# A change to a kernel

A Trainium2 kernel in raw Bass. Each change is traced through the code before it is run; then its result is given, and at the end why.

## The inputs

From the reference program:

~~~python
D_MODEL = 1024
BATCH = 1
SEQ = 256
DEPTH = 4
N_MIXERS = 3
EXPAND = 2
D_INNER = EXPAND * D_MODEL
CONF_KERNEL = 31
SHORT_KERNEL = 3
FOX_HEADS = 16
FOX_HEAD_DIM = D_INNER // FOX_HEADS
Q_BLOCK = 128
NORM_EPS = 1e-6
N_A = (DEPTH + 2) // 3
N_B = (DEPTH + 1) // 3
N_C = DEPTH // 3
DEPTH_2 = 1
HEAD_DIM = 64
REL_BUCKETS = 32
REL_MAX_DIST = 2048
A_HEADS = 8
A_IDX_HEADS = 4
A_IDX_DIM = 64
A_TOPK_MAX = 256
B_HEADS = 8
B_KV_HEADS = 2
B_GROUP = B_HEADS // B_KV_HEADS
B_CMP_LEN = 32
B_CMP_STRIDE = 16
B_SEL_LEN = 64
B_SEL_TOPK_MAX = 16
B_WINDOW = 512
B_Q_BLOCK = 64
C_GROUPS = ((128, 1), (512, 4), (2048, 16))
C_HEADS_PER_GROUP = 4
C_HEADS = C_HEADS_PER_GROUP * len(C_GROUPS)
C_PAD = 2048
REL_HEADS = A_HEADS + B_HEADS + C_HEADS
D_FF = ((8 * D_MODEL + 3 * 256 - 1) // (3 * 256)) * 256
IN_TOTAL = sum(IN_SIZES)
_gather_rows = jax.vmap(lambda a, i: a[i])
_drawn_inputs = setup_inputs
def setup_inputs(seed=0):
    out = dict(first_inputs(seed))
    for name, value in second_inputs(seed + 1).items():
        if name != "x":
            out[name + "_2"] = value
    return out
def setup_inputs(seed=0):
    import zlib
    import numpy as np
    out = dict(_drawn_inputs(seed))
    spreads = {}
    factors = {'a_conv_b': 3.17,
     'a_ln_b': 5.69,
     'b_q_norm': 3.242,
     'b_k_norm': 3.532,
     'qk_norm_g_2': 2.785}
    for name, (base, spread) in spreads.items():
        noise = np.random.default_rng([zlib.crc32(name.encode()), seed]).standard_normal(out[name].shape)
        drawn = base * np.exp(spread * noise) if base else spread * noise
        out[name] = jnp.asarray(drawn.astype(out[name].dtype))
    for name, factor in factors.items():
        out[name] = (out[name] * factor).astype(out[name].dtype)
    return out
~~~

## The kernel

This version passes the check below. Parts that the changes do not touch are left out, as marked.

~~~python
from contextlib import ExitStack
import numpy as np
import concourse.bass as bass
from concourse import mybir
F32 = mybir.dt.float32
F32R = mybir.dt.float32r
ALU = mybir.AluOpType
ACT = mybir.ActivationFunctionType
AX = mybir.AxisListType.X
P = 128
S = 256
TB = S // P
D = 1024
KD = D // P
E = 2048
KE = E // P
# ... lines 17 to 20 left out
TAPS_POOL = TAPS - TAPS_DVE
SHORT = 3
FH = 16
FD = E // FH
# ... lines 25 to 27 left out
NCMP = (S - 32) // 16 + 1
# ... lines 29 to 34 left out
HALVES = 4
HALF = KD * P
UNIT = KD * 2 * P
TABLE = 384
COPIES = 16
ROWS_APART = P // COPIES
HEADS2 = A_H + B_H + C_H
C_ID, C_ONE, C_B64, C_E1, C_E2 = 0, 128, 256, 384, 384 + 31
C_MASK = C_E2 + 62
C_CMP = C_MASK + S
C_END = C_CMP + 2 * NCMP
# ... lines 46 to 51 left out
def constants():
# ... lines 53 to 61 left out
    for tb in range(TB):
        end = 16 * np.arange(NCMP)[None, :] + 31
# ... lines 64 to 66 left out
        for half in range(2):
# ... lines 68 to 78 left out
def program(nc, t, out):
    ctx = ExitStack()
    with ctx:
        place = [(nc.sbuf_base + 31) // 32 * 32]
        def sb(name, cols, rows=P, dt=F32):
# ... lines 84 to 86 left out
        def over(name, at, tiles):
            return nc.alloc_sbuf_tensor_at(name, [P, tiles * S], F32R, offset=at)[:, :].rearrange("p (k t) -> p k t", t=S)
        def sem(name):
            return ctx.enter_context(nc.semaphore(name))
        cst = sb("cst", C_END)
        ident = cst[:, C_ID:C_ID + P]
        ones = cst[:, C_ONE:C_ONE + P]
        blk64 = cst[:, C_B64:C_B64 + P]
        xT = sb("xT", KD * S)[:, :].rearrange("p (k t) -> p k t", t=S)
# ... lines 96 to 101 stand in the diff
        whi = sb("whi", HALVES * HALF, dt=F32R)
        wlo = sb("wlo", HALVES * HALF, dt=F32R)
        at_wide = place[0]
        wide = sb("wide", 38 * S)
        yb = wide[:, 0:KE * S].rearrange("p (k t) -> p k t", t=S)
        zb = wide[:, KE * S:38 * S].rearrange("p (k t) -> p k t", t=S)
        T = wide[:, 0:HEADS2 * S].rearrange("p (h s) -> p h s", s=S)
        oT = wide[:, HEADS2 * S:38 * S].rearrange("p (k t) -> p k t", t=S)
        at_qk = place[0]
        qk = sb("qk", 16 * 2 * S)[:, :].rearrange("p (g a t) -> p g a t", a=2, t=S)
        qk_tiles = qk.rearrange("p g a t -> p (g a) t")
        at_vb = place[0]
        vb_flat = sb("vb", TB * E)
        vb = vb_flat[:, :].rearrange("p (b n) -> p b n", b=TB)
        y_hi = over("y_hi", at_wide, KE)
# ... lines 117 to 122 stand in the diff
            if i < 20:
                return wide[:, (8 + i) * S:(10 + i) * S].rearrange("p (k t) -> p k t", t=S)
            return qk_tiles[:, i - 4:i - 2, :]
        cols = sb("cols", 88 + 96 + 48)
        convw = sb("convw", 2 * TAPS * KE)
        taps = convw[:, :].rearrange("p (j k c) -> p j k c", j=2, k=TAPS)
        small = sb("small", 256)
        s_r = over("s_r", place[0], 18).rearrange("p k t -> p (k t)")
        scratch = sb("scratch", 4608)
# ... lines 132 to 143 left out
        PT = scratch[:, 2304:2304 + 6 * 384].rearrange("p (r w) -> p r w", w=384)
        bank = [ctx.enter_context(nc.psum_tensor(f"bank{i}", [P, 512], F32)) for i in range(8)]
# ... lines 146 to 151 left out
        FQ, FK, QK2, POS, ROWB, ROWC = 48, 49, 50, 56, 88, 88 + 96
        def short_w(k, c):
            return cols[:, ROWC + k * KE + c:ROWC + k * KE + c + 1]
        eps = small[:, 0:1]
        gq = small[:, 1:6]
# ... lines 157 to 166 left out
        half_done = sem("half_done")
# ... lines 168 to 170 left out
        y_raw = sem("y_raw")
        y_hid = sem("y_hid")
        y_split = sem("y_split")
# ... lines 174 to 187 left out
        std_done = sem("std_done")
# ... lines 189 to 193 left out
        def wait(eng, s, value):
            if value > 0:
                eng.wait_ge(s, value)
        def chain(dve, ins):
            steps[0] += 1
            ins.then_inc(step, 1)
            dve.wait_ge(step, steps[0])
        units = []
        def unit_in(w, segments, dve=False, plain=False):
            parts, at = [], 0
            for c0, n in segments:
                parts.append((KD, at, n, w[:, c0:c0 + n].rearrange("(k p) n -> p k n", p=P)))
                at += n
            units.append((at, parts))
            cut(len(units) - 1, True, dve, plain)
            return len(units) - 1
        def unit_out(w, k0, nk, d, dve=True):
            src = w[k0 * P:(k0 + nk) * P, d * P:(d + 1) * P].rearrange("(k p) n -> p k n", p=P)
# ... lines 212 to 217 stand in the diff
            return ring[:, at:at + nk * w].rearrange("p (k n) -> p k n", n=w)
        halves = []
# ... lines 220 to 233 stand in the diff
                if not plain:
                    splits.append(len(halves) - 1)
                n_hi.append(len(splits))
        def hs(u):
            return range(first_half[u], first_half[u + 1] if u + 1 < len(first_half) else len(halves))
        def last(u):
            return hs(u)[-1]
        def is_split(h):
            return n_hi[h] > (n_hi[h - 1] if h else 0)
        def ahead(u):
            q = n_hi[last(u)] - is_split(last(u)) + HALVES - 1
            plain = [v for v in range(u, len(units)) if not is_split(last(v))][:1]
            hs_ = [h for h in splits[:q + 1] if not plain or halves[h][0] < plain[0] + RING]
            return hs_[-1] if hs_ else -1
        def piece(buf, h):
            _, _, k, n, _ = halves[h]
            n = P if n == FH else n
            at = ((n_hi[h] - 1) % HALVES) * HALF
            return buf[:, at:at + k * n].rearrange("p (k n) -> p k n", n=n)
        def landed(eng, u):
            before = sum(len(units[v][1]) for v in range(u % RING, u + 1, RING))
            eng.wait_ge(unit_loaded[u % RING], 16 * before)
        def n_dve(h):
            return sum(halves[i][4] for i in splits[:n_hi[h]])
        def split_ready(pe, h):
            pe.wait_ge(hi_done, n_hi[h])
            if halves[h][4]:
                pe.wait_ge(lo_dve, n_dve(h))
            else:
                pe.wait_ge(lo_pool, n_hi[h] - n_dve(h))
        hi_at, dve_at, pool_at = [0], [0], [0]
        def hi_to(act, h_last):
            while hi_at[0] <= min(h_last, len(halves) - 1):
                h = hi_at[0]
                hi_at[0] += 1
                if not is_split(h):
                    continue
                u, src, k, n, _ = halves[h]
                landed(act, u)
                q = n_hi[h] - 1
                if q >= HALVES:
                    act.wait_ge(half_done, splits[q - HALVES] + 1)
                nc.scalar.copy(piece(whi, h)[:, :, 0:n], src).then_inc(hi_done, 1)
# ... lines 277 to 285 left out
        def lo_dve_to(dve, h_last):
            lo_to(dve, nc.vector, dve_at, True, lo_dve, h_last)
# ... lines 288 to 290 left out
        def group(free):
            groups.append(free)
            return len(groups) - 1
        def take_bank(pe, g):
            if g >= 2:
                wait(pe, *groups[g - 2])
            return bank[g % 2]
        NPH = 6
# ... lines 299 to 316 left out
        def plan_conf(ph, j):
# ... lines 318 to 320 left out
            def z_group(i):
                n["z"].append((group((sz_done, j * 8 + i + 1)), unit_in(w, [(2 * E + i * 2 * P, 2 * P)], True)))
            for c in range(KE):
                n["vg"].append((group((u_done, j * KE + c + 1)), unit_in(w, [(c * P, P), (E + c * P, P)], plain=True)))
                if c % 4 == 3:
                    z_group(c // 4)
            for i in range(4, 8):
                z_group(i)
# ... lines 329 to 355 stand in the diff
        def plan_short(ph):
            w = t["c_w_in"][0]
            n = {"ph": ph, "uc": [], "bz": []}
            for c in range(KE):
                n["uc"].append((group((c_cu, c + 1)), unit_in(w, [(c * P, P), (2 * E + c * P, P)], True)))
                n["bz"].append((group((y_raw, 32 + c + 1)), unit_in(w, [(E + c * P, P), (3 * E + c * P, P)], True)))
# ... lines 362 to 401 left out
            n["out"] = plan_out_ffn(ph, t["w_ffn_out_2"][0], KF, KF // 2)
            return n
        conf0 = plan_conf(0, 0)
        fox = plan_fox(1)
        short = plan_short(2)
        conf1 = plan_conf(3, 1)
# ... lines 408 to 414 stand in the diff
        def rms_act(act, ph):
# ... lines 416 to 429 stand in the diff
            for g in range(0 if ph == 0 else 3, 4):
                rms_sum(pe, ph, g)
        def rms_dve(dve, ph):
            dve.wait_ge(std_done, ph + 1)
            nc.vector.reciprocal(rr[:, 0:S], std[:, 0:S]).then_inc(rr_done, 1)
            dve.wait_ge(rr_done, ph + 1)
            def low(g):
                dve.wait_ge(xh_done, 4 * ph + g + 1)
                nc.vector.tensor_tensor(xl[:, 2 * g:2 * g + 2, :], sqb[:, 2 * g:2 * g + 2, :],
                                        xh[:, 2 * g:2 * g + 2, :].bitcast(F32), ALU.subtract).then_inc(xn_done, 1)
            for k in range(KD):
                nc.vector.scalar_tensor_tensor(sqb[:, k, :], xT[:, k, :], norm_g(GAIN[ph], k), rr[:, 0:S],
                                               ALU.mult, ALU.mult).then_inc(xr_done, 1)
# ... lines 443 to 445 left out
        def products(out, pairs):
            n = len(pairs)
            for i, ((lh, ll), (rh, rl)) in enumerate(pairs):
                nc.tensor.matmul(out, lh, rh, start=(i == 0), stop=False)
                nc.tensor.matmul(out, lh, rl, start=False, stop=False)
                mm = nc.tensor.matmul(out, ll, rh, start=False, stop=(i == n - 1))
            return mm
        def proj_T(pe, g, u, first=False, ph=0):
            b = take_bank(pe, g)
            for a, h in enumerate(hs(u)):
                o = b[:, a * S:(a + 1) * S]
                if is_split(h):
                    split_ready(pe, h)
                    wh, wl = piece(whi, h), piece(wlo, h)
                else:
                    landed(pe, u)
                for k in range(KD):
                    if first and a == 0:
                        pe.wait_ge(xn_done, 4 * ph + k // 2 + 1)
                    if not is_split(h):
                        mm = nc.tensor.matmul(o, halves[h][1][:, k, :], sqb[:, k, :], start=(k == 0), stop=(k == KD - 1))
                        continue
                    nc.tensor.matmul(o, wh[:, k, :], xh[:, k, :], start=(k == 0), stop=False)
                    nc.tensor.matmul(o, wh[:, k, :], xl[:, k, :], start=False, stop=False)
                    mm = nc.tensor.matmul(o, wl[:, k, :], xh[:, k, :], start=False, stop=(k == KD - 1))
                mm.then_inc(half_done, 1)
        def proj_N(pe, g, u):
            b = take_bank(pe, g)
            landed(pe, u)
            w = units[u][0]
            for tb in range(TB):
                for k in range(KD):
# ... lines 478 to 501 stand in the diff
                b = take_bank(pe, g)
                hh = [h for u in us for h in hs(u)]
                k0 = 0
                for h in hh:
                    split_ready(pe, h)
                    wh, wl = piece(whi, h), piece(wlo, h)
                    a, kk = divmod(k0, nk)
                    o = b[:, a * S:(a + 1) * S]
                    for k in range(halves[h][2]):
                        if kk + k not in seen:
                            seen.add(kk + k)
                            pe.wait_ge(ready, base + kk + k + 1)
                        nc.tensor.matmul(o, wh[:, k, :], hi[:, kk + k, :], start=(kk + k == 0), stop=False)
                        nc.tensor.matmul(o, wh[:, k, :], lo[:, kk + k, :], start=False, stop=False)
                        mm = nc.tensor.matmul(o, wl[:, k, :], hi[:, kk + k, :], start=False, stop=(kk + k == nk - 1))
                    k0 += halves[h][2]
                    mm.then_inc(half_done, 1)
        def group_done(eng, u):
            eng.wait_ge(half_done, last(u) + 1)
        def act_ahead(act, u):
            hi_to(act, ahead(u))
        def dve_ahead(dve, u):
            lo_dve_to(dve, ahead(u))
        def out_act(act, n):
            end = n["out"][-1][0]
            for kb, g, u in n["out"]:
                if kb == end and g >= 1:
                    rms_square(act, n["ph"] + 1, g - 1)
                act_ahead(act, u)
        def out_dve(dve, n):
            end = n["out"][-1][0]
            for kb, g, u in n["out"]:
# ... lines 534 to 540 stand in the diff
                act_ahead(act, us[-1])
        def out_dve_ffn(dve, n):
            for i, (g, us) in enumerate(n["out"]):
                dve_ahead(dve, us[-1])
                group_done(dve, us[-1])
                nc.vector.tensor_tensor(xT[:, 2 * i:2 * i + 2, :], bank[g % 2][:, :].rearrange("p (a t) -> p a t", t=S),
                                        xT[:, 2 * i:2 * i + 2, :], ALU.add).then_inc(x_done, 1)
        yr = sb("yr", 3 * S)[:, :].rearrange("p (r t) -> p r t", t=S)
        def y_slot(eng, m):
            wait(eng, y_split, m - 2)
            return yr[:, m % 3, :]
        def y_high(act, m, dst):
            act.wait_ge(y_raw, m + 1)
            nc.scalar.copy(dst, yr[:, m % 3, :]).then_inc(y_hid, 1)
        def y_low(dve, m, hi, dst):
            dve.wait_ge(y_hid, m + 1)
            nc.vector.tensor_tensor(dst, yr[:, m % 3, :], hi.bitcast(F32), ALU.subtract).then_inc(y_split, 1)
        for n_, y0 in ((conf0, 0), (fox, 16), (short, 32), (conf1, 48), (ffn, 64)):
# ... lines 559 to 561 left out
        def conf_z(act, n, i):
# ... lines 563 to 565 left out
            nc.scalar.activation(zb[:, 2 * i:2 * i + 2, :], bank[g % 2][:, :].rearrange("p (a t) -> p a t", t=S),
                                 ACT.Silu).then_inc(sz_done, 1)
        def conf_act(act, n):
# ... lines 569 to 579 left out
            def square(c):
                act.wait_ge(conv_done, j * KE + c + 1)
                wait(act, sqm_done, j * KE + c - 3)
                nc.scalar.activation(sq4[:, c % 4, :], yb[:, c, :], ACT.Square).then_inc(sqd_done, 1)
# ... lines 584 to 659 left out
                nc.gpsimd.tensor_tensor(y_slot(pool, n["y0"] + c), yb[:, c, :], zb[:, c, :], ALU.mult).then_inc(y_raw, 1)
            lo_pool_to(pool, last(n["out"][-1][2]))
        def conf_dve(dve, n):
# ... lines 663 to 681 left out
            for c in range(KE + 1):
                if c < KE:
# ... lines 684 to 686 left out
                    for k in range(TAPS_DVE):
# ... lines 688 to 693 left out
                        if prev[a] is None and a == 1 and c >= 3:
                            ins = nc.vector.scalar_tensor_tensor(to[:, a, :], src, w, shift, ALU.mult, ALU.add)
                        elif prev[a] is None:
                            ins = nc.vector.tensor_scalar(to[:, a, :], src, w, None, ALU.mult)
                        else:
                            dve.wait_ge(step, prev[a])
                            ins = nc.vector.scalar_tensor_tensor(to[:, a, :], src, w, to[:, a, :], ALU.mult, ALU.add)
# ... lines 701 to 790 left out
        def qk_pe(pe, A, j, ready=None):
# ... lines 792 to 812 left out
                    nc.vector.tensor_tensor_reduce(Lb[:, p % 6, c0:c1], bank[2 + p % 2][:, c0:c1], part["bias"](tb), 1.0,
                                                   -3.0e38, ALU.add, ALU.max, mstat[:, r, 3 * tb + i:3 * tb + i + 1])\
# ... lines 815 to 833 left out
        def norm_dve(dve, A, j):
            job = A.jobs[j]
            r = j % 3
            n = len(job["parts"])
            dve.wait_ge(A.exp_done, 2 * A.first[j + 1])
# ... lines 839 to 853 left out
        def tr_pe(pe, A, j):
            for i, part in enumerate(A.jobs[j]["parts"]):
                p = A.first[j] + i
                pe.wait_ge(A.norm_done, 2 * p + 2)
                wait(pe, A.pt_copied, p - 1)
                b = bank[4 + p % 2]
                if part.get("cmp"):
                    for tb in range(TB):
                        mm = nc.tensor.transpose(b[0:NCMP, tb * P:(tb + 1) * P], Lb[:, p % 6, tb * P:tb * P + NCMP], ident)
                else:
                    for m in range(3):
                        mm = nc.tensor.transpose(b[:, m * P:(m + 1) * P], Lb[:, p % 6, m * P:(m + 1) * P], ident)
                mm.then_inc(A.tr_done, 1)
        def pt_act(act, A, j):
            for i, part in enumerate(A.jobs[j]["parts"]):
                p = A.first[j] + i
                act.wait_ge(A.tr_done, p + 1)
                wait(act, A.pv_done, p - 5)
                rows_, w = (NCMP, S) if part.get("cmp") else (P, 3 * P)
                nc.scalar.copy(PT[0:rows_, p % 6, 0:w], bank[4 + p % 2][0:rows_, 0:w]).then_inc(A.pt_copied, 1)
        def pv_pe(pe, A, j):
            job = A.jobs[j]
            tile, half, mw = job["tile"], job["half"], job["width"]
            for s, v in job.get("v_waits", []):
# ... lines 878 to 884 stand in the diff
                pe.wait_ge(A.pt_copied, p + 1)
                if part.get("cmp"):
                    mm = nc.tensor.matmul(o[:, 0:S], part["v"](0), PT[0:NCMP, p % 6, 0:S], start=(i == 0), stop=(i == n - 1))
                else:
                    nc.tensor.matmul(o[:, 0:S], part["v"](0), PT[:, p % 6, 0:S], start=(i == 0), stop=False)
                    mm = nc.tensor.matmul(o[:, P:S], part["v"](1), PT[:, p % 6, S:S + P], start=False, stop=(i == n - 1))
                mm.then_inc(A.pv_done, 1)
        fw = sg[0:FH, :, :]
        ssr = std[0:FH, :]
# ... lines 894 to 900 stand in the diff
        def sel_h(h, n):
            return c_sel[:, h:h + 1].to_broadcast((c_rows, n))
        fox_jobs = []
        for h in range(FH):
            part = {"q": qk[:, h, 0, :], "k": qk[:, h, 1, :],
                    "more": [(lambda tb, h=h: sel_h(h, P), lambda tb: c_neg[:, 0:(tb + 1) * P]),
                             (lambda tb: c_hl[:, tb * P:(tb + 1) * P], lambda tb, h=h: sel_h(h, (tb + 1) * P))],
# ... lines 908 to 917 stand in the diff
            g, u = n["f"]
            act_ahead(act, u)
            group_done(act, u)
            nc.scalar.activation(fw[:, 0, :], bank[g % 2][0:FH, 0:S], ACT.Identity, bias=fb).then_inc(f_e, 1)
            act.wait_ge(f_e, 1)
            nc.scalar.activation(fw[:, 1, :], fw[:, 0, :], ACT.Abs).then_inc(f_e, 1)
            act.wait_ge(f_e, 2)
# ... lines 925 to 956 stand in the diff
                    y_high(act, n["y0"] + j - 3, y_hi[:, j - 3, :])
            for h in (FH - 2, FH - 1):
                y_high(act, n["y0"] + h, y_hi[:, h, :])
            out_act(act, n)
# ... lines 961 to 1044 stand in the diff
        cac = scratch[:, 1800:1800 + 2 * S].rearrange("p (r w) -> p r w", w=S)
        def short_act(act, n):
            rms_act(act, n["ph"])
            for c in range(KE):
                g, u = n["uc"][c]
                act_ahead(act, u)
                group_done(act, u)
                wait(act, c_cu, c - 1)
                nc.scalar.copy(ccg[:, c % 2, :], bank[g % 2][:, S:2 * S]).then_inc(c_cg, 1)
# ... lines 1054 to 1056 left out
                wait(act, y_raw, n["y0"] + c - 1 if c >= 2 else 0)
                nc.scalar.activation(csz[:, c % 2, :], bank[g % 2][:, S:2 * S], ACT.Silu).then_inc(c_sz, 1)
# ... lines 1059 to 1062 left out
        def short_dve(dve, n):
# ... lines 1064 to 1066 left out
            for c in range(KE):
# ... lines 1068 to 1070 left out
                nc.vector.tensor_tensor(cup[:, c % 2, 2:S + 2], bank[g % 2][:, 0:S], ccg[:, c % 2, :], ALU.mult).then_inc(c_cu, 1)
# ... lines 1072 to 1080 left out
                nc.vector.tensor_tensor(y_slot(dve, n["y0"] + c), bank[g % 2][:, 0:S], cac[:, c % 2, :], ALU.mult).then_inc(y_raw, 1)
# ... lines 1082 to 1093 left out
        for i, (kind, g, u) in enumerate(mixers["in"]):
# ... lines 1095 to 1101 left out
        IK, IQ = qk[:, 0, 1, :], qk[:, 1, :, :]
        AQ, BQ, KS, KW, CQ, CK = 2, 4, 6, 7, 8, 11
# ... lines 1104 to 1133 left out
        for hh in range(C_SLOTS):
# ... lines 1135 to 1335 left out
            def scale(m, q, b):
                dve.wait_ge(m_rb, m + 1)
                s0 = RAW_OF[normed[q]]
                gcol = gain[0 if s0 == 0 else AQ if s0 < BQ else BQ if s0 < KS else KS if s0 < CQ else CQ if s0 < CK else CK]
                wd = S if s0 == 0 else 2 * S
                flat = qk[:, s0, :, :].rearrange("p a t -> p (a t)")[:, 0:wd]
                nc.vector.scalar_tensor_tensor(flat, flat, gcol, b[:, 0:wd], ALU.mult, ALU.mult).then_inc(m_n, 1)
# ... lines 1343 to 1390 left out
            def sums(q):
                pe.wait_ge(m_sq, q + 1)
                nc.tensor.matmul(bank[7][0:32, :], cst[:, C_E2 + 30 - 2 * q:C_E2 + 62 - 2 * q], msq[q % 2],
                                 start=(q == 0), stop=(q == NORMED - 1)).then_inc(m_ss, 1)
# ... lines 1395 to 1436 left out
            def spread(m, b):
                wait(pe, m_n, m - 1)
                rows_q = sel_early[:, m * P:(m + 1) * P] if m < len(EARLY) else sel_late[:, (m - len(EARLY)) * P:(m - len(EARLY) + 1) * P]
                nc.tensor.matmul(b[:, :], rows_q, mrr_hi, start=True, stop=False)
                nc.tensor.matmul(b[:, :], rows_q, mrr_lo, start=False, stop=True).then_inc(m_rb, 1)
# ... lines 1442 to 1491 left out
                nc.vector.tensor_tensor(y_slot(dve, n["y0"] + i), bank[g % 2][:, S:2 * S], sg[:, i % 2, :], ALU.mult).then_inc(y_raw, 1)
# ... lines 1493 to 1643 left out
    cst, hot, sel = constants()
# ... lines 1645 to 1652 left out
~~~

## The check

Each version is built for the chip and then run in the instruction-level simulator with its race detector on. The run must end, and the outputs must be finite and agree with the reference within bounds. A version can fail by a data race, a semaphore race, a deadlock, NaN or inf, wrong values, a read of memory that it has not written, or a refusal by the build. The simulator fills memory that was never written with NaN and refuses most reads of bytes that still belong to an earlier tile.

## Change 1, to the kernel above

~~~diff
--- before.py
+++ after.py
@@ -96,6 +96,7 @@
         sqb = sb("sqb", KD * S)[:, :].rearrange("p (k t) -> p k t", t=S)
         xh = sb("xh", KD * S, dt=F32R)[:, :].rearrange("p (k t) -> p k t", t=S)
         xl = sb("xl", KD * S, dt=F32R)[:, :].rearrange("p (k t) -> p k t", t=S)
+        at_std = place[0]
         std = sb("std", 2 * S)
         rr = sb("rr", 2 * S)
         ring = sb("ring", RING * UNIT)
@@ -117,6 +118,7 @@
         y_lo = over("y_lo", at_wide + 4 * KE * S, KF)
         h_lo = over("h_lo", at_qk, KF)
         m_hl = over("m_hl", at_vb, 2 * KD)
+        std_r = over("std_r", at_std, 2).rearrange("p k t -> p (k t)")
         def mixt(i):
             if i < 8:
                 return sqb[:, i:i + 2, :]
@@ -212,6 +214,11 @@
             units.append((P, [(nk, 0, P, src)]))
             cut(len(units) - 1, False, dve)
             return len(units) - 1
+        def unit_rows(w, k0, nk, c0, width, per):
+            src = w[k0 * P:(k0 + nk) * P, c0:c0 + width].rearrange("(k p) n -> p k n", p=P)
+            units.append((width, [(nk, 0, width, src)]))
+            cut(len(units) - 1, False, True, rows_of=per)
+            return len(units) - 1
         def raw(u, nk):
             w = units[u][0]
             at = (u % RING) * UNIT
@@ -220,14 +227,14 @@
         splits = []
         n_hi = []
         first_half = []
-        def cut(u, by_columns, dve, plain=False):
+        def cut(u, by_columns, dve, plain=False, rows_of=None):
             first_half.append(len(halves))
             w, nk = units[u][0], units[u][1][0][0]
             src = raw(u, nk)
             if by_columns:
                 pieces = [(src[:, :, c:min(c + P, w)], nk, min(P, w - c)) for c in range(0, w, P)]
             else:
-                per = -(-nk // -(-nk // KD))
+                per = rows_of or -(-nk // -(-nk // KD))
                 pieces = [(src[:, k:min(k + per, nk), :], min(per, nk - k), w) for k in range(0, nk, per)]
             for i, (ap, k, n) in enumerate(pieces):
                 halves.append((u, ap, k, n, dve and len(halves) % 2 == 0))
@@ -329,27 +336,21 @@
             n["out"] = plan_out(t["a_w_out"][j], KE)
             return n
         f_raw, f_sq, f_ss, f_std, f_rr = sem("f_raw"), sem("f_sq"), sem("f_ss"), sem("f_std"), sem("f_rr")
-        f_rb, f_n, f_c, f_v, f_z, f_e = sem("f_rb"), sem("f_n"), sem("f_c"), sem("f_v"), sem("f_z"), sem("f_e")
+        f_rb, f_n, f_c, f_e = sem("f_rb"), sem("f_n"), sem("f_c"), sem("f_e")
+        f_bk, f_ev = sem("f_bk"), sem("f_ev")
+        FOX_PAIRS = [("z", 0), ("v", 0), ("v", 1), ("z", 1), ("v", 2), ("z", 2), ("v", 3), ("z", 3)]
+        def evicted(kind, h):
+            return (f_ev, 2 * FOX_PAIRS.index((kind, h // 4)) + 2)
         def plan_fox(ph):
             w = t["b_w_in"][0]
             n = {"ph": ph}
             n["f"] = (group((f_e, 1)), unit_in(w, [(4 * E, FH)], True))
-            n["qk"] = [(group((f_raw, i + 1)), unit_in(w, [(i % 2 * E + i // 2 * 2 * P, 2 * P)], True)) for i in range(FH)]
-            n["z"], n["v"], n["rb"], n["at"] = [], [], [], {}
-            for j in range(-2, FH):
-                if j == 0:
-                    n["rb"] += [group((f_n, 2 * i + 2)) for i in range(2)]
-                if 0 <= j < FH - 2:
-                    n["rb"].append(group((f_n, 2 * j + 6)))
-                if j < 0 or (j >= 3 and j % 2 == 1 and len(n["z"]) < 8):
-                    i = len(n["z"])
-                    n["z"].append((group((f_z, i + 1)), unit_in(w, [(3 * E + i * 2 * P, 2 * P)], True)))
-                    n["at"][j] = ("z", i)
-                elif j % 2 == 0:
-                    i = len(n["v"])
-                    n["v"].append((group((f_v, i + 1)), unit_in(w, [(2 * E + i * 2 * P, 2 * P)], plain=True)))
-                    n["at"][j] = ("v", i)
-            assert len(n["z"]) == len(n["v"]) == 8 and len(n["rb"]) == FH
+            n["qk"] = [[unit_rows(w, 2 * i, 2, (G % 2) * E + G // 2 * 8 * P, 8 * P, 1) for i in range(4)] for G in range(4)]
+            n["slots"] = []
+            for s, (kind, i) in enumerate(FOX_PAIRS):
+                c0 = (3 if kind == "z" else 2) * E + i * 4 * P
+                n["slots"] += [(kind, i, s, a, unit_rows(w, 4 * a, 4, c0, 4 * P, 2)) for a in range(2)]
+            n["obank"] = (0, 1, 2, 3)
             n["out"] = plan_out(t["b_w_out"][0], KE)
             return n
         c_cg, c_cu, c_sz = sem("c_cg"), sem("c_cu"), sem("c_sz")
@@ -408,7 +409,7 @@
         mixers = plan_mixers(4)
         ffn = plan_ffn(5)
         GAIN = [0, 2, 3, 1, 4, 5]
-        rms_bank = bank[2]
+        rms_bank = [bank[7 if ph == 2 else 2] for ph in range(NPH)]
         def rms_square(act, ph, g):
             act.wait_ge(x_done, 4 * ph + g + 1)
             nc.scalar.activation(sqb[:, 2 * g:2 * g + 2, :], xT[:, 2 * g:2 * g + 2, :], ACT.Square).then_inc(sq_done, 1)
@@ -416,14 +417,14 @@
             for g in range(0 if ph == 0 else 3, 4):
                 rms_square(act, ph, g)
             act.wait_ge(ss_done, ph + 1)
-            nc.scalar.activation(std[:, 0:S], rms_bank[:, 0:S], ACT.Sqrt, scale=1.0 / D, bias=eps).then_inc(std_done, 1)
+            nc.scalar.activation(std[:, 0:S], rms_bank[ph][:, 0:S], ACT.Sqrt, scale=1.0 / D, bias=eps).then_inc(std_done, 1)
             for g in range(4):
                 act.wait_ge(xr_done, KD * ph + 2 * g + 2)
                 nc.scalar.copy(xh[:, 2 * g:2 * g + 2, :], sqb[:, 2 * g:2 * g + 2, :]).then_inc(xh_done, 1)
         def rms_sum(pe, ph, g):
             pe.wait_ge(sq_done, 4 * ph + g + 1)
             for k in (2 * g, 2 * g + 1):
-                mm = nc.tensor.matmul(rms_bank[:, 0:S], ones, sqb[:, k, :], start=(k == 0), stop=(k == KD - 1))
+                mm = nc.tensor.matmul(rms_bank[ph][:, 0:S], ones, sqb[:, k, :], start=(k == 0), stop=(k == KD - 1))
             if g == 3:
                 mm.then_inc(ss_done, 1)
         def rms_pe(pe, ph):
@@ -478,24 +479,29 @@
                     mm = nc.tensor.matmul(b[:, tb * S:tb * S + w], sqb[:, k, tb * P:(tb + 1) * P], raw(u, KD)[:, k, :],
                                           start=(k == 0), stop=(k == KD - 1))
             mm.then_inc(half_done, len(hs(u)))
-        def out_pe(pe, n, hi, lo, nk, ready, base=0):
-            for kb, g, u in n["out"]:
-                b = bank[4 + g]
-                for a, h in enumerate(hs(u)):
-                    o = b[:, a * S:(a + 1) * S]
-                    split_ready(pe, h)
-                    wh, wl = piece(whi, h), piece(wlo, h)
-                    for k in range(KD):
-                        kk = kb * KD + k
-                        if g == 0 and a == 0:
-                            pe.wait_ge(ready, base + kk + 1)
-                        first, end = kk == 0 and a == 0, kk == nk - 1
-                        nc.tensor.matmul(o, wh[:, k, :], hi[:, kk, :], start=first, stop=False, skip_group_check=True)
-                        nc.tensor.matmul(o, wh[:, k, :], lo[:, kk, :], start=False, stop=False, skip_group_check=True)
-                        mm = nc.tensor.matmul(o, wl[:, k, :], hi[:, kk, :], start=False, stop=end, skip_group_check=True)
-                    mm.then_inc(half_done, 1)
-                if kb == nk // KD - 1 and g >= 1:
-                    rms_sum(pe, n["ph"] + 1, g - 1)
+        def out_pe(pe, n, hi, lo, nk, ready, base=0, at=0):
+            for i in range(at, len(n["out"])):
+                out_unit(pe, n, i, hi, lo, nk, ready, base)
+        def out_bank(n, g):
+            return bank[n.get("obank", (4, 5, 6, 7))[g]]
+        def out_unit(pe, n, i, hi, lo, nk, ready, base):
+            kb, g, u = n["out"][i]
+            b = out_bank(n, g)
+            for a, h in enumerate(hs(u)):
+                o = b[:, a * S:(a + 1) * S]
+                split_ready(pe, h)
+                wh, wl = piece(whi, h), piece(wlo, h)
+                for k in range(KD):
+                    kk = kb * KD + k
+                    if g == 0 and a == 0:
+                        pe.wait_ge(ready, base + kk + 1)
+                    first, end = kk == 0 and a == 0, kk == nk - 1
+                    nc.tensor.matmul(o, wh[:, k, :], hi[:, kk, :], start=first, stop=False, skip_group_check=True)
+                    nc.tensor.matmul(o, wh[:, k, :], lo[:, kk, :], start=False, stop=False, skip_group_check=True)
+                    mm = nc.tensor.matmul(o, wl[:, k, :], hi[:, kk, :], start=False, stop=end, skip_group_check=True)
+                mm.then_inc(half_done, 1)
+            if kb == nk // KD - 1 and g >= 1:
+                rms_sum(pe, n["ph"] + 1, g - 1)
         def out_pe_ffn(pe, n, hi, lo, nk, ready, base):
             seen = set()
             for g, us in n["out"]:
@@ -534,7 +540,7 @@
                 dve_ahead(dve, u)
                 if kb == end:
                     group_done(dve, u)
-                    nc.vector.tensor_tensor(xT[:, 2 * g:2 * g + 2, :], bank[4 + g][:, :].rearrange("p (a t) -> p a t", t=S),
+                    nc.vector.tensor_tensor(xT[:, 2 * g:2 * g + 2, :], out_bank(n, g)[:, :].rearrange("p (a t) -> p a t", t=S),
                                             xT[:, 2 * g:2 * g + 2, :], ALU.add).then_inc(x_done, 1)
         def out_act_ffn(act, n):
             for g, us in n["out"]:
@@ -878,7 +884,7 @@
                 pe.wait_ge(s, v)
             if half == 0:
                 wait(pe, A.o_done, A.o_base + tile - 1 if tile >= 2 else 0)
-            o = bank[6 + tile % 2][64 * half:64 * half + mw, :]
+            o = job["o"] if "o" in job else bank[6 + tile % 2][64 * half:64 * half + mw, :]
             n = len(job["parts"])
             for i, part in enumerate(job["parts"]):
                 p = A.first[j] + i
@@ -894,7 +900,7 @@
         c_rows = 32 + FH
         c_sel = y_lo[0:c_rows, 16, 0:FH]
         c_hl, c_neg = y_lo[0:c_rows, 17, :], y_lo[0:c_rows, 18, :]
-        rr_hl = y_lo[0:c_rows, 19:21, :].rearrange("p a t -> p (a t)")
+        rr_hl = [y_lo[0:c_rows, 19:21, :].rearrange("p a t -> p (a t)"), std_r[0:c_rows, :]]
         f_hi, f_lo = sem("f_hi"), sem("f_lo")
         f_ch = sem("f_ch")
         cpos, csum = sq4[0:FH, 0, :], sq4[0:FH, 1, :]
@@ -908,10 +914,23 @@
                     "bias": lambda tb: cst[:, C_MASK + P:C_MASK + S] if tb == 0 else cst[:, C_MASK:C_MASK + S],
                     "v": lambda sblk, h=h: vb[:, sblk, h * P:(h + 1) * P]}
             fox_jobs.append({"parts": [part], "tile": h, "half": 0, "width": P, "waits": [(f_n, 4 * (h // 2) + 4)],
-                             "v_waits": [(f_v, h // 2 + 1)]})
+                             "o": bank[6][:, h % 2 * S:(h % 2 + 1) * S], "v_waits": [evicted("v", h)]})
         fox_jobs[0]["waits"].append((f_c, 7))
         AF = Jobs("fox", fox_jobs, y_raw, fox["y0"])
-        fsq = [scratch[:, 900 + 512 * i:900 + 512 * i + 512] for i in range(2)]
+        fsq = [scratch[:, 900 + 512 * i:900 + 512 * i + 512] for i in range(4)]
+        def tile_ready(eng, n, G, b):
+            if b < 3:
+                eng.wait_ge(f_bk, 3 * G + b + 1)
+            else:
+                group_done(eng, n["qk"][G][3])
+        def slot_unit(n, j):
+            return n["slots"][2 + j][4] if 2 + j < len(n["slots"]) else n["out"][2 + j - len(n["slots"])][2]
+        LOOP_SLOTS = 2 * len(FOX_PAIRS) - 2
+        def rb_row(s):
+            m, a = divmod(s, 2)
+            return 4 * (2 * (m // 4) + a) + m % 4
+        def rb_bank(s):
+            return bank[4 + s % 2] if s < 8 else bank[7]
         def fox_act(act, n):
             act.wait_ge(skew_written, 64)
             rms_act(act, n["ph"])
@@ -925,32 +944,48 @@
             nc.scalar.activation(fw[:, 1, :], fw[:, 1, :], ACT.Exp, scale=-1.0).then_inc(f_e, 1)
             act.wait_ge(f_e, 3)
             nc.scalar.activation(fw[:, 1, :], fw[:, 1, :], ACT.Ln, bias=1.0).then_inc(f_e, 1)
-            for h, (g, u) in enumerate(n["qk"]):
-                act_ahead(act, u)
+            def root(stage):
+                act.wait_ge(f_ss, 8 * stage + 8)
+                nc.scalar.activation(ssr, bank[7][0:FH, :], ACT.Sqrt, scale=1.0 / FD, bias=eps[0:FH, :]).then_inc(f_std, 1)
+            def high(stage):
+                act.wait_ge(f_rr, stage + 1)
+                nc.scalar.copy(rr_hl[stage][0:FH, :], rr[0:FH, :]).then_inc(f_hi, 1)
+            for G in range(4):
+                for i, u in enumerate(n["qk"][G]):
+                    act_ahead(act, u)
+                    if (G, i) == (0, 2):
+                        act.wait_ge(f_c, 5)
+                        nc.scalar.copy(c_hl[0:FH, :], csum).then_inc(f_ch, 1)
+                    if (G, i) == (2, 1):
+                        root(0)
+                    if (G, i) == (2, 2):
+                        high(0)
+                for b in range(4):
+                    tile_ready(act, n, G, b)
+                    wait(act, f_ss, 4 * G - 3 + b)
+                    nc.scalar.activation(fsq[b], bank[b][:, :], ACT.Square).then_inc(f_sq, 1)
+            def evict(j):
+                kind, i, s, a, u = n["slots"][2 + j]
+                if a == 0:
+                    return
                 group_done(act, u)
-                wait(act, f_ss, h - 1)
-                nc.scalar.activation(fsq[h % 2], bank[g % 2][:, :], ACT.Square).then_inc(f_sq, 1)
-                nc.scalar.copy(qk[:, h // 2 * 2:h // 2 * 2 + 2, h % 2, :], bank[g % 2][:, :].rearrange("p (r t) -> p r t", t=S)).then_inc(f_raw, 1)
-            act.wait_ge(f_c, 5)
-            nc.scalar.copy(c_hl[0:FH, :], csum).then_inc(f_ch, 1)
-            act.wait_ge(f_ss, FH)
-            nc.scalar.activation(ssr, bank[7][0:FH, :], ACT.Sqrt, scale=1.0 / FD, bias=eps[0:FH, :]).then_inc(f_std, 1)
-            act.wait_ge(f_rr, 1)
-            nc.scalar.copy(rr_hl[0:FH, :], rr[0:FH, :]).then_inc(f_hi, 1)
-            for j in range(-2, FH + 1):
-                if 0 <= j < FH:
+                for b in range(2):
+                    if kind == "z":
+                        nc.scalar.activation(zb[:, 4 * i + 2 * b:4 * i + 2 * b + 2, :], bank[b][:, :].rearrange("p (a t) -> p a t", t=S),
+                                             ACT.Silu).then_inc(f_ev, 1)
+                    else:
+                        nc.scalar.copy(vb[:, b, i * 4 * P:(i + 1) * 4 * P], bank[b][:, :]).then_inc(f_ev, 1)
+            act_ahead(act, n["slots"][0][4])
+            root(1)
+            high(1)
+            hi_to(act, last(slot_unit(n, 0)))
+            evict(-1)
+            for j in range(FH + 1):
+                if j < FH:
                     exps_act(act, AF, j)
-                if j in n["at"]:
-                    kind, i = n["at"][j]
-                    g, u = n[kind][i]
-                    act_ahead(act, u)
-                    group_done(act, u)
-                    if kind == "z":
-                        nc.scalar.activation(zb[:, 2 * i:2 * i + 2, :], bank[g % 2][:, :].rearrange("p (a t) -> p a t", t=S),
-                                             ACT.Silu).then_inc(f_z, 1)
-                    else:
-                        nc.scalar.copy(vb[:, :, i * S:(i + 1) * S], bank[g % 2][:, :].rearrange("p (b n) -> p b n", b=TB))\
-                            .then_inc(f_v, 1)
+                hi_to(act, last(slot_unit(n, j + 1)))
+                if j < LOOP_SLOTS:
+                    evict(j)
                 if j >= 1:
                     pt_act(act, AF, j - 1)
                 if j >= 3:
@@ -961,84 +996,166 @@
         def fox_dve(dve, n):
             rms_dve(dve, n["ph"])
             dve_ahead(dve, n["f"][1])
+            nc.vector.tensor_scalar(rr_hl[0], cst[0:c_rows, 0:2 * S], 0.0, None, ALU.mult).then_inc(f_c, 1)
+            nc.vector.tensor_scalar(rr_hl[1], cst[0:c_rows, 0:2 * S], 0.0, None, ALU.mult).then_inc(f_c, 1)
+            nc.vector.tensor_tensor(c_sel, ident[0:c_rows, 0:FH], ident[0:c_rows, 32:32 + FH], ALU.add).then_inc(f_c, 1)
+            nc.vector.tensor_scalar(c_hl, cst[0:c_rows, C_MASK:C_MASK + S], 0.0, None, ALU.mult).then_inc(f_c, 1)
             dve.wait_ge(f_e, 4)
-            nc.vector.scalar_tensor_tensor(cpos, fw[:, 0, :], 0.0, fw[:, 1, :], ALU.min, ALU.subtract).then_inc(f_c, 1)
-            dve.wait_ge(f_c, 1)
+            chain(dve, nc.vector.scalar_tensor_tensor(cpos, fw[:, 0, :], 0.0, fw[:, 1, :], ALU.min, ALU.subtract))
             nc.vector.tensor_tensor_scan(csum, ones[0:FH, 0:1].to_broadcast((FH, S)), cpos, 0.0, ALU.mult, ALU.add).then_inc(f_c, 1)
-            nc.vector.tensor_scalar(c_hl, cst[0:c_rows, C_MASK:C_MASK + S], 0.0, None, ALU.mult).then_inc(f_c, 1)
-            nc.vector.tensor_scalar(rr_hl, cst[0:c_rows, 0:2 * S], 0.0, None, ALU.mult).then_inc(f_c, 1)
-            nc.vector.tensor_tensor(c_sel, ident[0:c_rows, 0:FH], ident[0:c_rows, 32:32 + FH], ALU.add).then_inc(f_c, 1)
-            for g, u in n["qk"]:
-                dve_ahead(dve, u)
-            dve.wait_ge(f_ch, 1)
-            nc.vector.tensor_tensor(c_hl[32:c_rows, :], csum, c_hl[0:FH, :].bitcast(F32), ALU.subtract).then_inc(f_c, 1)
-            dve.wait_ge(f_c, 6)
-            nc.vector.tensor_scalar(c_neg, c_hl.bitcast(F32), -1.0, None, ALU.mult).then_inc(f_c, 1)
-            dve.wait_ge(f_std, 1)
-            nc.vector.reciprocal(rr[0:FH, :], ssr).then_inc(f_rr, 1)
-            dve.wait_ge(f_hi, 1)
-            nc.vector.tensor_tensor(rr_hl[32:c_rows, :], rr[0:FH, :], rr_hl[0:FH, :].bitcast(F32), ALU.subtract).then_inc(f_lo, 1)
-            def scale(i):
-                dve.wait_ge(f_rb, i + 1)
-                gain = gq[:, 0:1] if i % 2 == 0 else cols[:, FK:FK + 1]
+            def scale(s):
+                dve.wait_ge(f_rb, s + 1)
+                m, a = divmod(s, 2)
+                gain = gq[:, 0:1] if a == 0 else cols[:, FK:FK + 1]
                 for r in range(2):
-                    at = qk[:, i // 2 * 2 + r, i % 2, :]
-                    nc.vector.scalar_tensor_tensor(at, at, gain, bank[n["rb"][i] % 2][:, r * S:(r + 1) * S], ALU.mult, ALU.mult).then_inc(f_n, 1)
-            dve_ahead(dve, n["z"][1][1])
-            for i in range(2):
-                scale(i)
+                    at = qk[:, 2 * m + r, a, :]
+                    nc.vector.scalar_tensor_tensor(at, at, gain, rb_bank(s)[:, r * S:(r + 1) * S], ALU.mult, ALU.mult).then_inc(f_n, 1)
+            def inverse(stage):
+                dve.wait_ge(f_std, stage + 1)
+                nc.vector.reciprocal(rr[0:FH, :], ssr).then_inc(f_rr, 1)
+            def low(stage):
+                dve.wait_ge(f_hi, stage + 1)
+                nc.vector.tensor_tensor(rr_hl[stage][32:c_rows, :], rr[0:FH, :], rr_hl[stage][0:FH, :].bitcast(F32), ALU.subtract)\
+                    .then_inc(f_lo, 1)
+            for G in range(4):
+                for i, u in enumerate(n["qk"][G]):
+                    dve_ahead(dve, u)
+                    if (G, i) == (0, 2):
+                        dve.wait_ge(f_ch, 1)
+                        nc.vector.tensor_tensor(c_hl[32:c_rows, :], csum, c_hl[0:FH, :].bitcast(F32), ALU.subtract).then_inc(f_c, 1)
+                        dve.wait_ge(f_c, 6)
+                        nc.vector.tensor_scalar(c_neg, c_hl.bitcast(F32), -1.0, None, ALU.mult).then_inc(f_c, 1)
+                    if (G, i) == (2, 1):
+                        inverse(0)
+                    if (G, i) == (2, 2):
+                        low(0)
+                    if G == 3:
+                        scale(2 * i)
+                        scale(2 * i + 1)
+                for b in range(4):
+                    tile_ready(dve, n, G, b)
+                    h = G // 2 * 8 + 2 * b
+                    nc.vector.tensor_copy(qk[:, h:h + 2, G % 2, :], bank[b][:, :].rearrange("p (r t) -> p r t", t=S)).then_inc(f_raw, 1)
+            dve_ahead(dve, n["slots"][0][4])
+            inverse(1)
+            low(1)
+            lo_dve_to(dve, last(slot_unit(n, 0)))
             for j in range(FH + 3):
                 if j < FH:
-                    if j in n["at"]:
-                        kind, i = n["at"][j]
-                        lo_dve_to(dve, last(n[kind][i][1]))
                     scores_dve(dve, AF, j)
-                    if j + 2 < FH:
-                        scale(j + 2)
+                lo_dve_to(dve, last(slot_unit(n, j + 1)))
+                if 2 <= j < 10:
+                    scale(j + 6)
                 if 1 <= j <= FH:
                     norm_dve(dve, AF, j - 1)
                 if j >= 3:
                     y_low(dve, n["y0"] + j - 3, y_hi[:, j - 3, :], y_lo[:, j - 3, :])
                 if 2 <= j < FH + 2:
                     h = j - 2
+                    dve.wait_ge(*evicted("z", h))
                     dve.wait_ge(AF.pv_done, h + 1)
-                    nc.vector.tensor_tensor(y_slot(dve, n["y0"] + h), bank[6 + h % 2][:, 0:S], zb[:, h, :], ALU.mult).then_inc(y_raw, 1)
+                    nc.vector.tensor_tensor(y_slot(dve, n["y0"] + h), fox_jobs[h]["o"], zb[:, h, :], ALU.mult).then_inc(y_raw, 1)
             out_dve(dve, n)
         def fox_pe(pe, n):
             rms_pe(pe, n["ph"])
             g, u = n["f"]
             proj_T(pe, g, u, True, n["ph"])
-            def sums(h):
-                pe.wait_ge(f_sq, h + 1)
-                nc.tensor.matmul(bank[7][0:FH, :], cst[:, C_E1 + 15 - h:C_E1 + 15 - h + FH], fsq[h % 2],
-                                 start=(h == 0), stop=(h == FH - 1)).then_inc(f_ss, 1)
-            for h, (g, u) in enumerate(n["qk"]):
-                proj_T(pe, g, u)
-                if h >= 1:
-                    sums(h - 1)
-            proj_T(pe, *n["z"][0])
-            sums(FH - 1)
-            proj_T(pe, *n["z"][1])
-            for i in range(2):
-                fox_rb(pe, n, i)
+            def sums(i):
+                pe.wait_ge(f_sq, i + 1)
+                if i == 8:
+                    pe.wait_ge(f_std, 1)
+                nc.tensor.matmul(bank[7][0:FH, :], cst[:, C_E1 + 15 - i:C_E1 + 15 - i + FH], fsq[i % 4],
+                                 start=(i % 8 == 0), stop=(i % 8 == 7)).then_inc(f_ss, 1)
+            def triple(o, k, wh, wl, first):
+                nc.tensor.matmul(o, wh, xh[:, k, :], start=first, stop=False, skip_group_check=True)
+                nc.tensor.matmul(o, wh, xl[:, k, :], start=False, stop=False, skip_group_check=True)
+                return nc.tensor.matmul(o, wl, xh[:, k, :], start=False, stop=(k == KD - 1), skip_group_check=True)
+            def qk_half(G, k, h):
+                split_ready(pe, h)
+                wh, wl = piece(whi, h), piece(wlo, h)
+                for b in range(4):
+                    if k == 0 and G == 0 and b == 0:
+                        pe.wait_ge(f_e, 1)
+                    if k == 0 and G >= 1:
+                        pe.wait_ge(f_raw, 4 * G - 3 + b)
+                        pe.wait_ge(f_sq, 4 * G - 3 + b)
+                    for r in range(2):
+                        c = (2 * b + r) * P
+                        mm = triple(bank[b][:, r * S:(r + 1) * S], k, wh[:, 0, c:c + P], wl[:, 0, c:c + P], k == 0 and r == 0)
+                    if k == KD - 1 and b < 3:
+                        mm.then_inc(f_bk, 1)
+                mm.then_inc(half_done, 1)
+            def z_half(k0, h):
+                split_ready(pe, h)
+                wh, wl = piece(whi, h), piece(wlo, h)
+                for kk in range(2):
+                    for c in range(4):
+                        mm = triple(bank[c // 2][:, c % 2 * S:(c % 2 + 1) * S], k0 + kk, wh[:, kk, c * P:(c + 1) * P],
+                                    wl[:, kk, c * P:(c + 1) * P], k0 + kk == 0 and c % 2 == 0)
+                mm.then_inc(half_done, 1)
+            def v_half(k0, h):
+                split_ready(pe, h)
+                wh, wl = piece(whi, h), piece(wlo, h)
+                for kk in range(2):
+                    k = k0 + kk
+                    for tb in range(TB):
+                        o, ts = bank[tb][:, :], slice(tb * P, (tb + 1) * P)
+                        nc.tensor.matmul(o, xh[:, k, ts], wh[:, kk, :], start=(k == 0), stop=False)
+                        nc.tensor.matmul(o, xh[:, k, ts], wl[:, kk, :], start=False, stop=False)
+                        mm = nc.tensor.matmul(o, xl[:, k, ts], wh[:, kk, :], start=False, stop=(k == KD - 1))
+                mm.then_inc(half_done, 1)
+            def slot_half(j, hh):
+                kind, i, s, a, u = n["slots"][2 + j]
+                if a == 0 and hh == 0:
+                    if s == 0:
+                        pe.wait_ge(f_raw, 16)
+                        pe.wait_ge(f_sq, 16)
+                    else:
+                        pe.wait_ge(f_ev, 2 * s)
+                (z_half if kind == "z" else v_half)(4 * a + 2 * hh, hs(u)[hh])
+            def spread(s):
+                if s in (0, 8):
+                    pe.wait_ge(f_lo, s // 8 + 1)
+                if s < 8:
+                    wait(pe, f_n, 2 * s - 2)
+                elif s > 8:
+                    pe.wait_ge(f_n, 2 * s)
+                nc.tensor.matmul(rb_bank(s)[:, :], sel_h(rb_row(s), P), rr_hl[s // 8], start=True, stop=True).then_inc(f_rb, 1)
+            for G in range(4):
+                for k in range(KD):
+                    qk_half(G, k, hs(n["qk"][G][k // 2])[k % 2])
+                    if G and k == 0:
+                        for b in range(4):
+                            sums(4 * G - 4 + b)
+                    if G == 3 and 1 <= k < 5:
+                        spread(2 * k - 2)
+                        spread(2 * k - 1)
+            slot_half(-2, 0)
+            for b in range(4):
+                sums(12 + b)
+            slot_half(-2, 1)
+            for hh in range(2):
+                slot_half(-1, hh)
             for j in range(FH + 2):
                 if j < FH:
                     qk_pe(pe, AF, j)
-                    if j + 2 < FH:
-                        fox_rb(pe, n, j + 2)
-                    if j in n["at"]:
-                        kind, i = n["at"][j]
-                        (proj_N if kind == "v" else proj_T)(pe, *n[kind][i])
+                if 2 <= j < 10:
+                    spread(j + 6)
+                if j < LOOP_SLOTS:
+                    for hh in range(2):
+                        slot_half(j, hh)
+                else:
+                    i = j - LOOP_SLOTS
+                    if i < 2:
+                        pe.wait_ge(f_ev, 2 * len(FOX_PAIRS))
+                    else:
+                        pe.wait_ge(AF.ttr_done, 2 * (FH - 3 + i))
+                    out_unit(pe, n, i, y_hi, y_lo, KE, y_split, n["y0"])
                 if 1 <= j <= FH:
                     tr_pe(pe, AF, j - 1)
                 if j >= 2:
                     pv_pe(pe, AF, j - 2)
-            out_pe(pe, n, y_hi, y_lo, KE, y_split, n["y0"])
-        def fox_rb(pe, n, i):
-            if i == 0:
-                pe.wait_ge(f_lo, 1)
-            b = take_bank(pe, n["rb"][i])
-            nc.tensor.matmul(b[:, :], sel_h(i, P), rr_hl, start=True, stop=True).then_inc(f_rb, 1)
+            out_pe(pe, n, y_hi, y_lo, KE, y_split, n["y0"], 4)
         cup = scratch[:, 0:2 * (S + 2)].rearrange("p (r w) -> p r w", w=S + 2)
         ccg = scratch[:, 600:600 + 2 * S].rearrange("p (r w) -> p r w", w=S)
         csz = scratch[:, 1200:1200 + 2 * S].rearrange("p (r w) -> p r w", w=S)
~~~

### Trace

1. The diff, in order.
 - `at_std`, `std_r`: an F32R view over `std`.
 - `unit_rows`, `cut(rows_of)`: weight units cut by rows.
 - `plan_fox`: 4x4 qk units, 16 slots (8 pairs), `obank` 0..3; semaphores `f_bk`, `f_ev` replace `f_v`, `f_z`.
 - `rms_bank`: a list, bank 7 for phase 2.
 - `out_pe` splits into `out_unit`; `out_dve` reads `out_bank`.
 - `pv_pe`: `job["o"]`, the halves of bank 6.
 - `rr_hl`: two stages. `fsq`: four buffers.
 - `fox_act`, `fox_dve`, `fox_pe`: new schedules.

2. Sizes. A qk unit is 2 rows x 1024 columns = 2048 = UNIT; its halves are 1 x 1024 = HALF. A slot unit is 4 x 512 = 2048, with halves 2 x 512 = 1024. `piece` and `raw` both fit.

3. Does `rr_hl[1]` over `std` lose data? DVE zeroes rows 0..47 (`f_c` 2) after `rms_dve` has read `std`. ScalarE waits for `f_c` 5 before it writes `ssr`. `high(1)` writes rows 0..15 only after `f_rr` 2, when `ssr` has been read. Rows 16..31 stay zero, and `c_sel` is zero there. The `f_c` count is 1, 2, 3, 4, scan 5, low 6, neg 7, which agrees with the job's wait for 7.

4. Accumulation. In `qk_half`, `start` is set at k=0, r=0 only, so r=1 finds clear bits and overwrites, as the Trainium skill's PSUM page describes for groups that share a bank. `z_half` starts at c%2==0, likewise. `v_half` fills a whole bank per token block. Sound.

5. Sum rows. `sums(i)` puts 4G+b into row i. `rb_row(s)` = 4(2(m//4)+a)+m%4; s=9 (m=4, a=1) gives 12, which is G=3, b=0: k of heads 8 and 9, correct. Stage 1 restarts bank 7 at i=8 after `f_std` 1. Rows 0..7 are then zero, and eps keeps the square root positive.

6. The G=3 interleave. PE finishes k=4 and increments `half_done`, then `spread(6)` waits for `f_n` 10. DVE at (3,2) runs `dve_ahead`, which looks three halves beyond k=5 and needs k=4 finished, which it is; then `scale(4)` gives `f_n` 10. No cycle. `spread(0)` waits for `f_lo` 1, from (2,2). `root(0)` needs `f_ss` 8, from PE at G=2, k=0, whose split is already made.

7. The transition. `act_ahead(slots[0])` needs the first half of slot 0; PE runs `slot_half(-2, 0)` on a split whose high part is made at (3,2). The `f_raw` 16 and `f_sq` 16 waits release banks 0..3. Sums 12..15 follow, then `root(1)`, `inverse(1)`, `high(1)`, `low(1)`. This closes.

8. Evictions. Pair s is evicted by ScalarE at j=2s-1 and raises `f_ev` to 2s+2; PE waits for 2s before pair s. Head 4 needs v1, pair 2, `evict(3)`, used at j=6. Head 12 needs z3, pair 7, `evict(13)`, used by DVE at j=14. Output units 2 and 3 wait for `ttr_done` 30 and 32, covering banks 2 and 3 if each part gives two increments; `qk_pe` and the scores are partly left out.

9. Bank 7. `spread(s)` for s>8 waits for `f_n` 2s, so the previous scale is done; s=8 waits for `f_lo` 2, after `root(1)` read it. Phase 2's `rms_sum` follows `sq_done`, itself after `x_done` on DVE. Banks 4 and 5: `tr_pe(0)` waits for a DVE norm issued after scales 6 and 7.

10. Does pv in bank 6 meet DVE's read of the other half? At PE trip j up to 16, `tr_pe(j-1)` waits for `norm_done` from DVE trip j, which follows y(j-3) of trip j-1: ordered. At j=17 there is no `tr_pe`, so pv(15) is not ordered against y(14). The columns are disjoint but the bank is one. Also, ScalarE's Square and DVE's `tensor_copy` both wait for the same `f_bk` and read the same bank. The Trainium skill's PSUM page says that such pairs, reads against reads included, raise a collision on the chip. Whether this detector counts accesses that share no written bytes is not printed. Both stay open as risks.

11. Middle trip of the loop, j=6. ScalarE: `exps_act(6)`, hi up to `slot_unit(7)` = slots[9], needing slots[7] finished, PE trip 5. DVE: scores 6, lo of the same unit, `scale(12)`, norm 5, y_low 3, y(4). PE `slot_half(6)` uses slots[8], split in trip 5. No cycle.

12. Last trips. ScalarE runs `for j in range(FH + 1)`, so its last call is at j=16: `hi_to(act, last(slot_unit(n, 17)))`, index 2+17-16 = 3, out[3]. DVE runs `for j in range(FH + 3)`, and its `lo_dve_to(dve, last(slot_unit(n, j + 1)))` is outside any guard. At j=17 that is `slot_unit(18)`, index 4, out[4]; at j=18 it is out[5].

13. Who makes the high parts of out[4]? After its loop ScalarE runs `y_high` for heads 14 and 15, and only then `out_act`, where `act_ahead` reaches out[4]. `y_high` of head 15 waits for `y_raw` = y0+16. That increment is y(15), issued by DVE at j=17 under `if 2 <= j < FH + 2`, which stands after `lo_dve_to` in the same trip. The low part is the source minus the rounded high part, so it must wait for `hi_done` of out[4].

14. The cycle: DVE at j=17 waits for ScalarE's high part of out[4]; ScalarE waits in `y_high(15)` for `y_raw`; DVE would produce it later in the same trip. Could an earlier call have reached out[4]? Every ScalarE `hi_to` before is exact to `slot_unit(j+1)`, and the last `act_ahead` was at slots[0]. None did.

15. Does out[4] have a DVE half? `halves.append(... dve and len(halves) % 2 == 0)` gives one of two consecutive halves to DVE when the unit's `dve` is true. `plan_out` and `lo_to` are left out. `unit_out` defaults to true, nearly every other non-plain unit passes True, and `out_dve` calls `dve_ahead` on each output unit, so this is likely but not printed. With `dve` false, DVE would skip the halves and the cycle would vanish.

16. Next phase: short's first group is 25, bank 1, after xn_done, which follows all four `x_done` increments. Ordered.

17. Weighing: the cycle of step 14 does not depend on timing and needs only that the output units have DVE halves. The bank sharing of step 10 depends on how strict the detector is. The forecast is a deadlock at DVE trip 17, with a bank conflict second.

Verdict before the run: it deadlocks (chance of passing: 27 in 100).

### Result

The version failed with a data race.

~~~text
PsumBankConflict: PSUM bank conflict (core 0): Activation READ(bank0) and the earlier DVE READ(bank0) both use PSUM bank 0, partitions 0-31, and nothing orders them: the earlier instruction is DVE instruction #512 and engine Activation is only synchronized with DVE instructions through #508.
Prior Instruction I-15127 : DVE TensorCopy wait:S[f_bk]>=1 out=[dt.float32@qk_60_set:[[8192, 128], [512, 2], [1, 256]]] in=[dt.float32@bank0_set:[[512, 128], [1, 512]]]  update:S[f_raw]++1
Current Instruction I-18549 : ACT Activation wait:S[f_bk]>=1 out=[dt.float32@scratch_71_set+900:[[4608, 128], [1, 512]]] in=[dt.float32@bank0_set:[[512, 128], [1, 512]], 0, 1, 0] func=ActivationFunctionType.Square  update:S[f_sq]++1
~~~

## Trying a fix

Step 10 found this: Activation's Square (I-18549) and DVE's TensorCopy (I-15127, instruction #512) both wait only for `f_bk` 1 and read bank 0. The repair makes Square wait for the matching `f_raw`. It also mends step 10's bank 6 pair and the cycle of steps 12 to 14.

~~~diff
--- before.py
+++ after.py
@@ -915,5 +915,6 @@
                     "v": lambda sblk, h=h: vb[:, sblk, h * P:(h + 1) * P]}
             fox_jobs.append({"parts": [part], "tile": h, "half": 0, "width": P, "waits": [(f_n, 4 * (h // 2) + 4)],
-                             "o": bank[6][:, h % 2 * S:(h % 2 + 1) * S], "v_waits": [evicted("v", h)]})
+                             "o": bank[6][:, h % 2 * S:(h % 2 + 1) * S],
+                             "v_waits": [evicted("v", h)] + ([(y_raw, fox["y0"] + h)] if h else [])})
         fox_jobs[0]["waits"].append((f_c, 7))
         AF = Jobs("fox", fox_jobs, y_raw, fox["y0"])
@@ -963,4 +964,5 @@
                 for b in range(4):
                     tile_ready(act, n, G, b)
+                    act.wait_ge(f_raw, 4 * G + b + 1)
                     wait(act, f_ss, 4 * G - 3 + b)
                     nc.scalar.activation(fsq[b], bank[b][:, :], ACT.Square).then_inc(f_sq, 1)
@@ -1044,5 +1046,6 @@
                 if j < FH:
                     scores_dve(dve, AF, j)
-                lo_dve_to(dve, last(slot_unit(n, j + 1)))
+                if j <= FH:
+                    lo_dve_to(dve, last(slot_unit(n, j + 1)))
                 if 2 <= j < 10:
                     scale(j + 6)
~~~

DVE's copies precede the squares and need nothing from them in the same G, so the new wait closes no cycle. `pv_pe` of head h now follows y(h-1), which DVE issues in trip h+1, before PE's trip h+2. With the guard, DVE stops at out[3] like ScalarE, and `out_dve` makes the rest. The remaining risks are left-out lines, such as scratch placement and bank use in `qk_pe`, and the changed accumulation groups. A pass is somewhat more likely than not. Chance of passing: 66 in 100.

The patched version passed the check.

The check confirms that the patched version has no fault it detects, and it was not run on a chip. The `f_raw` wait cures the bank conflict and keeps the change's schedule. It gives up the overlap of `ACT.Square` with DVE's copy of the same tile. The `y_raw` wait and the `if j <= FH:` guard were not tested alone, so neither is proven necessary. The guard rests on output units having DVE halves, which is not printed.

## Why change 1 failed

Two engines may not access one PSUM bank and quadrant at the same time, reads against reads included; that is the rule of the Trainium skill's PSUM page, and the message shows that the check applies it to two reads. A shared wait on the producing matmul orders neither reader against the other. The kernel before the change was protected because ScalarE alone read the bank, for the Square and then the copy.

On a chip the fault is real whenever the two reads overlap in time: that page reports overlapping ScalarE and VectorE reads of one bank and quadrant raising `PSUM_COLLISION` on every measured execute, mostly with wrong data.

The trace in hindsight. Step 10 found the exact pair but left it open on whether the detector counts accesses that share no written bytes. The skill rule it cited names reads against reads, and the `f_ss` wait has the value -3 at the first tile, so nothing there gives an order. It should have closed as a fault.

Step 17 then ranked a cycle at DVE trip 17 first, though the pair occurs at G=0, b=0, before the head loop starts. "Depends on how strict the detector is" was no ground for that order.

The suspected second fault, steps 12 to 14, was never run, since the first run stopped earlier and the patched version already guards the call. Step 15 shows that it rests on lines that are not printed, so the pass does not prove the deadlock. The other open risk of step 10, pv(15) against the y(14) read in bank 6, was likewise not run without its new wait.

To carry over. When a change lets ScalarE and VectorE both read one PSUM bank in the same quadrant, check that a semaphore orders the two reads; a shared wait on the producing matmul does not, and two reads of one bank and quadrant already conflict.
